# A change to a kernel

A Trainium2 kernel in raw Bass. Each change is traced through the code before it is run; then its result is given, and at the end why.

## The inputs

From the reference program:

~~~python
D_MODEL = 1024
BATCH = 1
SEQ = 1024
DEPTH = 1
DEC_BATCH = 8
DEC_SEQ = 16
PAST_LEN = 256
CHUNK = 64
W_A = D_MODEL // 2
DK = 128
DV = 128
H_A = W_A // DK
W_B = D_MODEL // 2
N_BLK_B = 8
BLK_W_B = W_B // N_BLK_B
CONV_W = 4
RG_C = 8.0
MIX_W = W_A + W_B
IN_COLS = 4 * W_A + 2 * W_B
PEER_HEADS = 8
N_SUBKEYS = 128
N_EXPERTS = N_SUBKEYS * N_SUBKEYS
PEER_TOPK = 16
PEER_DQ = 256
PEER_DHALF = PEER_DQ // 2
PEER_BLOCK = 256
PLE_DIM = 256
EPS = 1e-6
kernel_name = "hgrn2_rglru_peer_streaming_step"
_drawn_inputs = setup_inputs
def setup_inputs(seed: int = 0) -> dict:
    key = jax.random.key(seed)
    ks = jax.random.split(key, 32)
    def nrm(k, shape, s):
        return jax.random.normal(k, shape, jnp.float32) * s
    a0 = jax.random.uniform(ks[13], (DEPTH, W_B), jnp.float32, minval=0.9, maxval=0.999)
    s0 = a0 ** (1.0 / RG_C)
    lam = jnp.log(s0) - jnp.log1p(-s0)
    return {
        "x_prompt": nrm(ks[0], (BATCH, SEQ, D_MODEL), 1.0),
        "x_sample": nrm(ks[1], (DEC_BATCH, DEC_SEQ, D_MODEL), 1.0),
        "state_hgrn": nrm(ks[2], (DEPTH, DEC_BATCH, H_A, DK, DV), 0.5),
        "state_rglru": nrm(ks[3], (DEPTH, DEC_BATCH, W_B), 0.5),
        "state_conv": nrm(ks[4], (DEPTH, DEC_BATCH, CONV_W - 1, W_B), 1.0),
        "p_prompt": nrm(ks[5], (DEPTH, BATCH, SEQ, PLE_DIM), 1.0),
        "p_sample": nrm(ks[6], (DEPTH, DEC_BATCH, DEC_SEQ, PLE_DIM), 1.0),
        "g_mix": 1.0 + nrm(ks[7], (DEPTH, D_MODEL), 0.02),
        "w_in": nrm(ks[8], (DEPTH, D_MODEL, IN_COLS), D_MODEL ** -0.5),
        "lower_bounds": nrm(ks[9], (DEPTH + 1, W_A), 0.1),
        "g_hgrn_norm": 1.0 + nrm(ks[10], (DEPTH, W_A), 0.02),
        "conv_w": nrm(ks[11], (DEPTH, CONV_W, W_B), CONV_W ** -0.5),
        "conv_b": nrm(ks[12], (DEPTH, W_B), 0.01),
        "w_rg_a": nrm(ks[14], (DEPTH, N_BLK_B, BLK_W_B, BLK_W_B), BLK_W_B ** -0.5),
        "b_rg_a": nrm(ks[15], (DEPTH, W_B), 0.01),
        "w_rg_x": nrm(ks[16], (DEPTH, N_BLK_B, BLK_W_B, BLK_W_B), BLK_W_B ** -0.5),
        "b_rg_x": nrm(ks[17], (DEPTH, W_B), 0.01),
        "lambda_rg": lam,
        "w_out": nrm(ks[18], (DEPTH, MIX_W, D_MODEL), MIX_W ** -0.5),
        "g_ffn": 1.0 + nrm(ks[19], (DEPTH, D_MODEL), 0.02),
        "w_peer_q": nrm(ks[20], (DEPTH, D_MODEL, PEER_HEADS * PEER_DQ), D_MODEL ** -0.5),
        "peer_keys": nrm(ks[21], (DEPTH, PEER_HEADS, 2, N_SUBKEYS, PEER_DHALF), PEER_DHALF ** -0.5),
        "peer_u": nrm(ks[22], (DEPTH, N_EXPERTS, D_MODEL), D_MODEL ** -0.5),
        "peer_v": nrm(ks[23], (DEPTH, N_EXPERTS, D_MODEL), PEER_HEADS ** -0.5),
        "g_ple": 1.0 + nrm(ks[24], (DEPTH, D_MODEL), 0.02),
        "w_ple_gate": nrm(ks[25], (DEPTH, D_MODEL, D_MODEL), D_MODEL ** -0.5),
        "w_ple": nrm(ks[26], (DEPTH, PLE_DIM, D_MODEL), PLE_DIM ** -0.5),
        "g_final": 1.0 + nrm(ks[27], (D_MODEL,), 0.02),
    }
def setup_inputs(seed=0):
    import zlib
    import numpy as np
    out = dict(_drawn_inputs(seed))
    spreads = {}
    factors = {'g_hgrn_norm': 3.636,
     'b_rg_a': 22.591,
     'b_rg_x': 8.0,
     'g_ple': 200.0,
     'g_final': 30.2,
     'g_ffn': 3.744}
    for name, (base, spread) in spreads.items():
        noise = np.random.default_rng([zlib.crc32(name.encode()), seed]).standard_normal(out[name].shape)
        drawn = base * np.exp(spread * noise) if base else spread * noise
        out[name] = __import__('jax').numpy.asarray(drawn.astype(out[name].dtype))
    for name, factor in factors.items():
        out[name] = (out[name] * factor).astype(out[name].dtype)
    return out
~~~

## The kernel

This version passes the check below. Parts that the changes do not touch are left out, as marked.

~~~python
import numpy as np
from contextlib import ExitStack
import concourse.bass as bass
from concourse import mybir
F32 = mybir.dt.float32
F32R = mybir.dt.float32r
F16 = mybir.dt.float16
U32 = mybir.dt.uint32
I32 = mybir.dt.int32
ALU = mybir.AluOpType
ACT = mybir.ActivationFunctionType
AX = mybir.AxisListType
D = 1024
KC = D // 128
SEQ, DB, DS = 1024, 8, 16
T = SEQ + DB * DS
NT = T // 128
NPT = SEQ // 128
# ... lines 19 to 22 left out
PH = 8
K = 16
# ... lines 25 to 33 left out
class Order:
    def __init__(self, eng, sem, per=None, i=0, before=0):
        self.eng, self.sem, self.per, self.i, self.n = eng, sem, per, i, 0
        self.before = before
    def did(self, ins):
        ins.then_inc(self.sem, 1)
        self.n += 1
        return self.value()
    def value(self):
        return self.n if self.per is None else self.i * self.per + (self.before + self.n)
    def settle(self):
        self.eng.wait_ge(self.sem, self.value())
    def close(self):
        assert self.per is None or self.n == self.per, (self.n, self.per)
class Program:
    def __init__(self, nc, a, out, ctx):
        self.nc, self.a, self.out, self.ctx = nc, a, out, ctx
        self.h = ctx.enter_context(nc.sbuf_tensor("h", [128, NT, D], F32))
        self.ident = ctx.enter_context(nc.sbuf_tensor("ident", [128, 128], F32))
        self.apart = None
def wait_apart(e, P, sem, value):
    e.wait_ge(sem, value)
# ... lines 56 to 58 left out
def load_and_constants(P):
    nc, a = P.nc, P.a
    zeroed, made = (P.ctx.enter_context(nc.semaphore(x)) for x in ("ident_zeroed", "ident_made"))
    P.h_in = [P.ctx.enter_context(nc.semaphore(f"h_in{i}")) for i in range(NT // 3)]
    P.apart = P.ctx.enter_context(nc.semaphore("apart"))
    with nc.Block() as block:
# ... lines 65 to 70 left out
        def _(e):
            nc.gpsimd.memset(P.ident[:], 0.0).then_inc(zeroed, 1)
# ... lines 73 to 80 left out
def norm_transpose(P, name, gain, xhi, xlo, blocks=False, beside=None, loading=False, plain=None):
    nc = P.nc
    with ExitStack() as ctx:
        sb = lambda n, s, d=F32: ctx.enter_context(nc.sbuf_tensor(f"{name}_{n}", s, d))
# ... lines 85 to 93 left out
        with nc.Block() as block:
# ... lines 95 to 123 left out
            def _(e):
                def mean(i):
                    e.wait_ge(squared, i * 3 + 3)
                    s3 = stat[:, i * 3:i * 3 + 3]
                    nc.vector.tensor_scalar(s3, s3, 1.0 / D, EPS, ALU.mult, ALU.add).then_inc(mean_ready, 1)
# ... lines 129 to 175 left out
NPAR = CW + 4
class ChannelParameters:
    def __init__(self, P):
        nc, self.P = P.nc, P
        sb = lambda n, shape: P.ctx.enter_context(nc.sbuf_tensor(n, shape, F32))
        self.par = sb("par", [128, 4, NPAR])
        self.lbraw = sb("lbraw", [128, 2, 4])
        self.tmp = sb("par_tmp", [128, 6, 4])
        self.par_in, self.par_ready, self.act_par, self.dve_par = (
            P.ctx.enter_context(nc.semaphore(n)) for n in ("par_in", "par_ready", "act_par", "dve_par"))
    def load(self, e):
        nc, a, par, lbraw, par_in = self.P.nc, self.P.a, self.par, self.lbraw, self.par_in
        with nc.allow_non_contiguous_dma(reason="small per-channel vectors"):
            for j, v in ((GN, a["g_hgrn_norm"]), (CB, a["conv_b"]), (BA, a["b_rg_a"]), (BX, a["b_rg_x"]),
                         (SP8, a["lambda_rg"])):
                e.dma_start(par[:, :, j], v[0].rearrange("(i p) -> p i", p=128)).then_inc(par_in, 16)
# ... lines 192 to 197 left out
    def scalar(self, e):
# ... lines 199 to 203 left out
        nc.scalar.activation(tmp[:, 5], tmp[:, 4], ACT.Ln).then_inc(act_par, 1)
    def vector(self, e):
        nc, par, lbraw, tmp = self.P.nc, self.par, self.lbraw, self.tmp
# ... lines 207 to 209 left out
        def link(ins):
            o.did(ins)
            o.settle()
# ... lines 213 to 217 left out
        v.tensor_tensor(tmp[:, 3], tmp[:, 3], par[:, :, SP8], ALU.max).then_inc(dve_par, 1)
        e.wait_ge(act_par, 2)
        link(v.tensor_tensor(tmp[:, 2], tmp[:, 0], tmp[:, 1], ALU.add))
        link(v.reciprocal(tmp[:, 2], tmp[:, 2]))
        link(v.tensor_tensor(par[:, :, LB], tmp[:, 0], tmp[:, 2], ALU.mult))
        link(v.tensor_scalar(par[:, :, LB1], par[:, :, LB], -1.0, 1.0, ALU.mult, ALU.add))
        v.tensor_scalar(tmp[:, 4], tmp[:, 3], 1.0, None, ALU.add).then_inc(dve_par, 1)
        e.wait_ge(act_par, 3)
        link(v.tensor_scalar(tmp[:, 0], tmp[:, 4], 1.0, None, ALU.is_equal))
        link(v.scalar_tensor_tensor(out=tmp[:, 1], in0=tmp[:, 4], scalar=-1.0, in1=tmp[:, 0],
                                    op0=ALU.add, op1=ALU.add))
        link(v.reciprocal(tmp[:, 1], tmp[:, 1]))
        link(v.tensor_tensor(tmp[:, 5], tmp[:, 5], tmp[:, 0], ALU.add))
        link(v.tensor_tensor(tmp[:, 5], tmp[:, 5], tmp[:, 1], ALU.mult))
        link(v.tensor_tensor(tmp[:, 5], tmp[:, 5], tmp[:, 3], ALU.mult))
        link(v.tensor_scalar(tmp[:, 2], par[:, :, SP8], -1.0, 0.0, ALU.mult, ALU.max))
        link(v.tensor_tensor(tmp[:, 2], tmp[:, 2], tmp[:, 5], ALU.add))
        link(v.tensor_scalar(par[:, :, SP8], tmp[:, 2], 8.0, None, ALU.mult))
        link(v.tensor_scalar(par[:, :, NSP8], tmp[:, 2], -8.0, None, ALU.mult))
class InputWeights:
# ... lines 238 to 241 left out
    def load(self, e, n, u):
        e.dma_start(self.raw[:, u], self.w_v[:, :, bass.ds(n * 128, 128)]).then_inc(self.w_in[u], 16)
# ... lines 244 to 246 left out
def project_inputs(P, xhi, xlo, z_dram, loads):
# ... lines 248 to 250 left out
    with ExitStack() as ctx:
        whi = ctx.enter_context(nc.sbuf_tensor("win_hi", [128, 2, KC, 128], F32R))
        wlo = ctx.enter_context(nc.sbuf_tensor("win_lo", [128, 2, KC, 128], F32R))
        zst = ctx.enter_context(nc.sbuf_tensor("z_stage", [128, 2, T], F32))
# ... lines 255 to 257 left out
        hi_done, lo_done, mm_done, z_ready = map(s, ("win_hi_done", "win_lo_done", "z_summed", "z_ready"))
        with nc.Block() as block:
            @block.sync
            def _(e):
# ... lines 262 to 266 left out
                def store(i, u):
                    e.wait_ge(z_ready, (i * 2 + u + 2) * NN)
                    e.dma_start(z_dram[bass.ds(i * 2 + u, 1)].rearrange("a p t -> p (a t)"),
                                zst[:, u]).then_inc(z_out[u], 16)
                P.channels.load(e)
                with e.Fori(0, NB // 2 - 1) as i:
# ... lines 273 to 281 left out
            def _(e):
# ... lines 283 to 295 left out
                with e.Fori(0, NB // 2 - 1) as i:
# ... lines 297 to 305 left out
            def _(e):
# ... lines 307 to 313 left out
                with e.Fori(0, NB // 2 - 1) as i:
# ... lines 315 to 318 left out
            def _(e):
                nc.tensor.sem_inc(mm_done, 2 * NN)
                with e.Fori(0, NB // 2) as i:
# ... lines 322 to 330 left out
def mixers(P, z_dram, cat):
    nc, a, out = P.nc, P.a, P.out
    with ExitStack() as ctx:
        def sb(n, shape, d=F32):
            return ctx.enter_context(nc.sbuf_tensor(f"mx_{n}", shape, d))
        used = []
# ... lines 337 to 350 stand in the diff
        vmask = sb("vmask", [128, DB, 128])
        qdz = sb("qdz", [128, DB * (128 + DS)])
        wg = sb("wg", [128, 2, 128])
        rows_in = sb("rows_in", [128, 128])
        cols_out = sb("cols_out", [128, 128])
        rows_out = sb("rows_out", [36, 128])
        mask_p = sb("mask_p", [128, 128])
        mask_s = sb("mask_s", [128, 128])
# ... lines 359 to 365 stand in the diff
        ps_kd = flat[:, 1536:1536 + T].rearrange("p (t c) -> p t c", c=128)
        ps_ds = flat[:, 0:2048].rearrange("p (c n) -> p c n", n=128)
# ... lines 368 to 397 stand in the diff
        def load_rows(e, i):
            cols = bass.ds(i * 128, 128)
            e.dma_start(rows_in[0:24, :], a["state_conv"][0, :, :, cols].rearrange("b j c -> (b j) c")
                        ).then_inc(in_rows, 16)
            e.dma_start(rows_in[24:32, :], a["state_rglru"][0, :, cols]).then_inc(in_rows, 16)
        def load_wg(e, i):
            for w, src in ((0, a["w_rg_a"]), (1, a["w_rg_x"])):
                for q in range(2):
                    e.dma_start(wg[64 * q:64 * q + 64, w, 64 * q:64 * q + 64],
                                src[0, bass.ds(i * 2 + q, 1)].rearrange("a c d -> c (a d)")).then_inc(in_wg, 16)
        with nc.Block() as block:
            @block.sync
# ... lines 410 to 415 stand in the diff
                for m, value in ((mask_p, 1.0), (mask_s, 1.0), (bmask, 1.0), (scan_mask, 1.0), (att, 0.0), (qdz, 0.0),
# ... lines 417 to 423 stand in the diff
                                                  pattern=[[1, 128]], channel_multiplier=-1))
                for m, pat in ((bmask[:], [[-DS, DB]]),):
                    o.did(nc.gpsimd.affine_select(out=m, in_=m, compare_op=ALU.is_ge, fill=0.0, base=0,
                                                  pattern=pat, channel_multiplier=1))
                o.did(nc.gpsimd.memset(scan_mask[:, 0:SEQ].rearrange("p (c n) -> p c n", n=CH)[:, :, 0:1], 0.0))
                o.did(nc.gpsimd.memset(scan_mask[:, SEQ:T].rearrange("p (c n) -> p c n", n=DS)[:, :, 0:1], 0.0))
                o.settle()
                o.did(nc.gpsimd.memset(mask_p[0:CH, CH:128], 0.0))
                o.did(nc.gpsimd.affine_select(out=mask_s[:].rearrange("p (b r) -> p b r", r=DS),
                                              in_=mask_s[:].rearrange("p (b r) -> p b r", r=DS),
                                              compare_op=ALU.is_ge, fill=0.0, base=0,
                                              pattern=[[-DS, DB], [0, DS]], channel_multiplier=1))
                o.did(nc.gpsimd.affine_select(out=bmask[:], in_=bmask[:], compare_op=ALU.is_ge, fill=0.0,
                                              base=DS - 1, pattern=[[DS, DB]], channel_multiplier=-1))
                o.settle()
# ... lines 439 to 449 stand in the diff
            def _(e):
                nc.sync.sem_inc(stored, NSTORE * 16)
                def unit(i, more):
                    cols = bass.ds(i * 128, 128)
                    if more:
                        e.wait_ge(state_t, i + 1)
                        load_rows(e, i + 1)
                        e.wait_ge(v_t, i + 1)
                        load_v(e, i + 1)
                        e.wait_ge(gates, i + 1)
                        load_wg(e, i + 1)
                        e.wait_ge(kdec_ready, i + 1)
                        load_f(e, i + 1)
                        load_g(e, i + 1)
                    e.wait_ge(st_ready, i + 1)
                    e.dma_start(out["hgrn_p"][0, 0, bass.ds(i, 1)].rearrange("a d v -> d (a v)"),
                                states[:, NCH]).then_inc(stored, 16)
                    e.wait_ge(sn_ready, i + 1)
                    e.dma_start(out["hgrn_s"][0, :, bass.ds(i, 1)].rearrange("b a d v -> d (b a) v"),
# ... lines 469 to 478 stand in the diff
                    e.dma_start(out["conv_p"][0, 0, :, cols], rows_out[0:3, :]).then_inc(stored, 16)
                    e.dma_start(out["conv_s"][0, :, :, cols].rearrange("b j c -> (b j) c"),
                                rows_out[3:27, :]).then_inc(stored, 16)
                    e.dma_start(out["rglru_p"][0, :, cols], rows_out[27:28, :]).then_inc(stored, 16)
# ... lines 483 to 513 stand in the diff
                        f(dst[:].rearrange("p (n w) -> p n w", w=NW), gps[:, at:at + 3, 0:NW], ACT.Sigmoid,
                          bias=cur[:, bias:bias + 1]).then_inc(done, 1)
                    e.wait_ge(sig_r, i + 1)
                    e.wait_ge(exp_cum, i * 2 + 2)
                    f(sf[:], r[:], ACT.Tanh, scale=cur[:, SP8:SP8 + 1]).then_inc(exp_a, 1)
                    e.wait_ge(exp_a, i * 2 + 1)
# ... lines 520 to 547 stand in the diff
                                         cur[:, CB:CB + 1], ALU.mult, ALU.add))
                    e.wait_ge(sig_f, i + 1)
                    v.tensor_scalar(sf[:], sf[:], cur[:, LB1:LB1 + 1], cur[:, LB:LB + 1],
                                    ALU.mult, ALU.add).then_inc(f_ready, 1)
                    e.wait_ge(f_ready, i + 1)
                    link(v.tensor_scalar(zf[:], sf[:], -1.0, 1.0, ALU.mult, ALU.add))
                    for j in range(1, 4):
                        tap = cur[:, CW + j:CW + j + 1]
                        link(v.scalar_tensor_tensor(out=xc[:, PROMPT], in0=xp[:, j:j + SEQ], scalar=tap,
                                                    in1=xc[:, PROMPT], op0=ALU.mult, op1=ALU.add))
                        ins = v.scalar_tensor_tensor(out=by(xc[:, SAMPLE], DS), in0=xs[:, :, j:j + DS], scalar=tap,
                                                     in1=by(xc[:, SAMPLE], DS), op0=ALU.mult, op1=ALU.add)
                        if j < 3:
                            link(ins)
# ... lines 562 to 567 stand in the diff
                    for cols, n in ((PROMPT, CH), (SAMPLE, DS)):
                        c = by(sf[:, cols], n)
                        ins = v.tensor_tensor(by(cum[:, cols], n), c[:, :, n - 1:n].broadcast_to(list(c.shape)), c,
                                              ALU.subtract)
                        if n == DS:
                            ins.then_inc(dl_ready, 1)
# ... lines 574 to 584 stand in the diff
                    o.settle()
                    v.tensor_copy(by(qdz[:], 128 + DS)[:, :, 0:DS], by(zq[:, SAMPLE], DS)).then_inc(qdz_ready, 1)
                    e.wait_ge(v_tok, i + 1)
                    for b in range(DB):
                        ins = v.tensor_scalar(vmask[:, b], vtok[:, NPT], bmask[:, b:b + 1], None, ALU.mult)
                    ins.then_inc(vmask_ready, 1)
                    wait_apart(e, P, att_sum, i + 1)
                    v.copy_predicated(att[:, 0:NPT], mask_p[:].bitcast(I32).rearrange("p (a n) -> p a n", a=1)
                                      .broadcast_to([128, NPT, 128]), ps_att[:, 0:NPT])
                    v.copy_predicated(att[:, NPT], mask_s[:].bitcast(I32), ps_att[:, NPT]).then_inc(att_ready, 1)
                    e.wait_ge(kdec_t, i + 1)
                    v.tensor_copy(kdtok[:], ps_kd).then_inc(kdec_tok, 1)
                    e.wait_ge(exp_a, i * 2 + 2)
                    link(v.tensor_tensor(cum[:], r[:], r[:], ALU.mult))
# ... lines 599 to 605 stand in the diff
                        if c % (NCH // 2) == 0:
                            e.wait_ge(ds_ready, i * 2 + c // (NCH // 2) + 1)
                        ins = v.scalar_tensor_tensor(out=states[:, c + 1], in0=states[:, c], scalar=e1[:, at:at + 1],
                                                     in1=ds_of(c), op0=ALU.mult, op1=ALU.add)
                        if c < NCH - 1:
                            link(ins)
                        else:
                            ins.then_inc(st_ready, 1)
                    e.wait_ge(dss_ready, i + 1)
                    e.wait_ge(in_s, (i + 1) * 16)
                    for b in range(DB):
                        at = SEQ + (b + 1) * DS - 1
                        ins = v.scalar_tensor_tensor(out=snew[:, b], in0=s0[:, b], scalar=e1[:, at:at + 1],
# ... lines 619 to 659 stand in the diff
                    last.then_inc(v_t, 1)
                    e.wait_ge(in_wg, (i + 1) * 64)
                    e.wait_ge(xc_ready, i + 1)
                    e.wait_ge(v_tok, i + 1)
                    for n in range(NN):
                        for w in range(2):
                            last = mm(gps[:, 3 * w + n, 0:NW], wg[:, w], xc[:, n * NW:(n + 1) * NW],
                                      start=True, stop=True)
                    last.then_inc(gates, 1)
                    e.wait_ge(qk_ready, i + 1)
                    e.wait_ge(sig_r, i + 1)
                    for t in range(NT):
                        cols = slice(t * 128, (t + 1) * 128)
                        last = mm(ps_att[:, t], e2[:, cols], zq[:, cols], start=True, stop=True)
# ... lines 674 to 676 left out
                    for t in range(NT):
                        last = tr(ps_kd[:, t], e3[:, t * 128:(t + 1) * 128], P.ident[:])
# ... lines 679 to 681 left out
                    for c in range(NCH):
                        t, half = c // 2, slice(CH * (c % 2), CH * (c % 2) + CH)
                        last = mm(ds_of(c), kdtok[half, t], vtok[half, t], start=True, stop=True)
                        if c % (NCH // 2) == NCH // 2 - 1:
                            last.then_inc(ds_ready, 1)
                    e.wait_ge(vmask_ready, i + 1)
                    for q in range(2):
# ... lines 689 to 694 stand in the diff
                        if t == 4:
                            e.wait_ge(sn_ready, i + 1)
                        mm(ps_o[:, t], att[:, t], vtok[:, t], start=True, stop=False, skip_group_check=True)
                        for q in range(2):
                            half = slice(CH * q, CH * q + CH)
                            mm(ps_o[half, t], zq[:, t * 128 + CH * q:t * 128 + CH * q + CH], states[:, 2 * t + q],
                               start=False, stop=True, skip_group_check=True)
                    mm(ps_o[:, NPT], att[:, NPT], vtok[:, NPT], start=True, stop=False, skip_group_check=True)
                    for b in range(DB):
                        last = mm(ps_o[:, NPT], qdz[:, b * 128:(b + 1) * 128], s0[:, b], start=False,
                                  stop=b == DB - 1, skip_group_check=True)
                    last.then_inc(o_sum, 1)
                    e.wait_ge(oc_ready, i + 1)
                    tr(ps_rows, cols_out[:], P.ident[:]).then_inc(oc_t, 1)
                    e.wait_ge(on_ready, i + 1)
                    for t in range(NT):
                        last = tr(ps_ont[:, t], on[:, t], P.ident[:])
                    last.then_inc(on_t, 1)
        nc.clear_and_free_semaphores(used)
        nc.all_engine_barrier()
def output_projection(P, cat):
    nc = P.nc
    w_v = P.a["w_out"][0].rearrange("(k p) c -> p k c", p=128)
    with ExitStack() as ctx:
        def sb(n, shape, d=F32):
            return ctx.enter_context(nc.sbuf_tensor(f"op_{n}", shape, d))
# ... lines 721 to 726 left out
        whi_done, wlo_done, chi_done, clo_done, summed, added = map(
            s, ("whi", "wlo", "chi", "clo", "summed", "added"))
        with nc.Block() as block:
# ... lines 730 to 736 left out
            def _(e):
                def c_hi(t):
                    nc.scalar.activation(chi[:, t % 3], cat[:, :, t * 128:(t + 1) * 128],
# ... lines 740 to 749 left out
            def _(e):
                def c_lo(t):
                    e.wait_ge(chi_done, t + 1)
                    nc.vector.tensor_tensor(clo[:, t % 3], cat[:, :, t * 128:(t + 1) * 128],
# ... lines 754 to 760 left out
                for t in range(NT):
                    e.wait_ge(summed, t + 1)
                    nc.vector.tensor_tensor(P.h[:, t], po[:, t % 3], P.h[:, t], ALU.add).then_inc(added, 1)
# ... lines 764 to 787 left out
class RouteLoads:
# ... lines 789 to 791 left out
        sb = lambda n, shape: self.ctx.enter_context(nc.sbuf_tensor(f"rs_{n}", shape, F32))
# ... lines 793 to 796 left out
    def load(self, e, n, u):
        for r in range(QR):
            e.dma_start(self.raw[32 * r:32 * r + 32, u], self.w_v[r, :, :, bass.ds(n * 128, 128)]
                        ).then_inc(self.w_in[u], 16)
        e.dma_start(self.kraw[:, u], self.keys[bass.ds(n, 1)].rearrange("a n c -> n (a c)")
# ... lines 802 to 805 left out
    def free(self):
        self.ctx.close()
def route_scores(P, xhi, xlo, sv, si, loads):
    nc = P.nc
    raw, kraw, w_in = loads.raw, loads.kraw, loads.w_in
    with ExitStack() as ctx:
        def sb(n, shape, d=F32):
            return ctx.enter_context(nc.sbuf_tensor(f"rs_{n}", shape, d))
# ... lines 814 to 816 left out
        q = sb("q", [128, T])
# ... lines 818 to 823 left out
        hi_done, lo_done, q_sum, q_ready, k_t, kt_ready, scored, ranked, self_ok = map(
            s, ("hi", "lo", "q_sum", "q_ready", "k_t", "kt", "scored", "ranked", "self"))
        LAST = HP // 2 - 1
        with nc.Block() as block:
# ... lines 828 to 863 left out
            def _(e):
# ... lines 865 to 870 left out
                def rank(i, u):
# ... lines 872 to 878 left out
                    wait_apart(e, P, o.sem, o.value())
# ... lines 880 to 882 left out
                    wait_apart(e, P, o.sem, o.value())
                    for t in range(NT):
                        o.did(v.max(val[t][:, 8:16], rest[:, t]))
                    wait_apart(e, P, o.sem, o.value())
# ... lines 887 to 904 left out
            def _(e):
# ... lines 906 to 908 left out
                with e.Fori(0, HP // 2) as i:
                    for u in range(2):
# ... lines 911 to 913 left out
                        nc.tensor.transpose(pk[:, u * 128:(u + 1) * 128], kraw[:, u], P.ident[:]).then_inc(k_t, 1)
# ... lines 915 to 930 left out
SUB = 32
NSUB = TD // SUB
QUAD = 4
# ... lines 934 to 940 left out
class Gathered:
    def __init__(self, P, ctx):
        nc = P.nc
        sb = lambda n, shape, d=F32: ctx.enter_context(nc.sbuf_tensor(f"ga_{n}", shape, d))
        s = lambda n: ctx.enter_context(nc.semaphore(f"ga_{n}"))
        self.rows = sb("rows", [128, GT, PH * K], U32)
# ... lines 947 to 952 left out
    def fetch(self, nc, table, m, dst, sem):
# ... lines 954 to 956 left out
        ).then_inc(sem, 16)
class OutputLoads:
    def __init__(self, P, ctx, region, w_dram, act_dram):
# ... lines 960 to 965 left out
        sem = lambda n: ctx.enter_context(nc.semaphore(f"eo_{n}"))
        self.wa_in = [sem(f"wa_in{u}") for u in range(2)]
        self.v_in = [sem(f"v_in{u}") for u in range(2)]
    def rows(self, e, g, jj):
# ... lines 970 to 988 left out
def experts(P, xhi, xlo, plain, ga, sv, si_of, region, act_dram, w_dram, after):
    nc = P.nc
    u_v = P.a["peer_u"][0].rearrange("(e x j) d -> x e j d", e=4, j=NK)
    with ExitStack() as ctx:
        def sb(n, shape, d=F32):
            return ctx.enter_context(nc.sbuf_tensor(f"ea_{n}", shape, d))
# ... lines 995 to 1002 left out
        rows = sb("rows", [128, 3, PH * K])
# ... lines 1004 to 1012 left out
        cur = sb("cur", [128, 2, 4, SUB], F16)
# ... lines 1014 to 1025 left out
        made, self_ok, shifted, exped, rows_ready, rows_t, picks_hi, picks_done = map(
            s, ("made", "self", "shifted", "exped", "rows", "rows_t", "picks_hi", "picks_done"))
        cur_ready, onehot_j, scaled_hi, scaled_lo, w_summed, w_ready = map(
# ... lines 1029 to 1047 left out
        with nc.Block() as block:
# ... lines 1049 to 1115 left out
            def _(e):
# ... lines 1117 to 1122 left out
                def gelu(q, r, n):
# ... lines 1124 to 1126 left out
                    nc.scalar.activation(stage[:, u, n * ND_W:(n + 1) * ND_W], pa[:, u, n, 0:ND_W],
                                         ACT.Gelu_apprx_tanh).then_inc(gelued, 1)
                def weights(i, v, q):
                    e.wait_ge(w_out[v], (i + 1) * 16)
                    e.wait_ge(w_summed, (i * 2 + v) * (2 * NB) + q + 1 + 4)
                    dst = wt[:, v, :, q * QUAD:(q + 1) * QUAD].rearrange("p j t -> p t j")
                    nc.scalar.activation(dst, pw[:, q % 2], ACT.Copy, scale=1.0 / G_SCALE).then_inc(w_ready, 1)
# ... lines 1134 to 1139 left out
                def exponentials(i):
                    e.wait_ge(shifted, i + 1)
                    nc.scalar.activation(rows[:, 2], rows[:, 2], ACT.Exp).then_inc(exped, 1)
# ... lines 1143 to 1171 left out
                nc.scalar.activation(ga.dots[:], ga.dots[:], ACT.Gelu_apprx_tanh).then_inc(ga.dots_gelu, 1)
            @block.vector
            def _(e):
# ... lines 1175 to 1194 left out
                def best_sums(o, i):
# ... lines 1196 to 1210 left out
                    wait_apart(e, P, o.sem, o.value())
                    for h in range(PH):
                        o.did(v_.max(best[:, h, 0:8], flat[h]))
                    wait_apart(e, P, o.sem, o.value())
                    for h in range(PH):
                        o.did(v_.max_index(at[:, h, 0:8], best[:, h, 0:8], flat[h]))
                    wait_apart(e, P, o.sem, o.value())
                    for h in range(PH):
                        o.did(v_.match_replace(flat[h], best[:, h, 0:8], flat[h], LOWEST))
                def next_sums(o, i):
                    wait_apart(e, P, o.sem, o.value())
                    for h in range(PH):
                        o.did(v_.max(best[:, h, 8:16], flat[h]))
                    wait_apart(e, P, o.sem, o.value())
# ... lines 1225 to 1292 left out
                def dot(m, r, before, dst):
                    e.wait_ge(fetched[r], before * 16 + 16)
                    v_.tensor_tensor_reduce(out=ring[r], in0=ring[r], in1=plain[:, m % GT], scale=1.0, scalar=0.0,
                                            op0=ALU.mult, op1=ALU.add, accum_out=dst).then_inc(ga.dotted, 1)
# ... lines 1297 to 1307 left out
                def keep_dots(n, per, first):
                    e.wait_ge(ga.dotted, n * per + (first + per))
                    v_.tensor_copy(ga.dots[:, bass.ds(n * per + first, per)], acc[:, 0:per]).then_inc(ga.dots_ready, 1)
# ... lines 1311 to 1318 left out
                PER = 5 * PH + 23
                def dense_picks(o, i, more):
                    e.wait_ge(ga.dots_ready, i + 1)
                    e.wait_ge(picks_done, i + 1)
                    steps = {0: lambda: next_sums(o, i + GT), 2: lambda: subkey(o, 0), 3: lambda: subkey(o, 1),
                             4: lambda: softmax(o, i + GT).then_inc(rows_ready, 1)}
# ... lines 1325 to 1341 left out
                with e.Fori(0, Q_W) as i:
                    m = 0
                    e.wait_ge(ga.dots_ready, i + (ND + 1))
                    for v in range(2):
                        n = i * 2 + v
                        v_.tensor_copy(cur[:, v], picks[:, :, bass.ds(n * SUB, SUB)]).then_inc(cur_ready, 1)
                        e.wait_ge(cur_ready, n + 1)
# ... lines 1349 to 1369 left out
            def _(e):
# ... lines 1371 to 1400 left out
                with e.Fori(0, ND) as i:
                    quad(i * Q_DENSE + GT)
                    quad(i * Q_DENSE + (GT + 1))
                    e.wait_ge(rows_ready, i + 1)
# ... lines 1405 to 1417 left out
def expert_outputs(P, ga, loads):
# ... lines 1419 to 1421 left out
    with ExitStack() as ctx:
        def sb(n, shape, d=F32):
            return ctx.enter_context(nc.sbuf_tensor(f"eo_{n}", shape, d))
# ... lines 1425 to 1434 left out
        HELD = ND // 2
        SEQ = tuple(x for t in range(HELD) for x in (t, HELD + t))
# ... lines 1437 to 1452 left out
        with nc.Block() as block:
# ... lines 1454 to 1460 left out
            def _(e):
                def rows(g, jj):
# ... lines 1463 to 1499 left out
            def _(e):
# ... lines 1501 to 1521 left out
                def add(g, t, q):
# ... lines 1523 to 1526 left out
                    v.tensor_tensor(h_t, part[:, q], h_t, ALU.add).then_inc(added, 1)
# ... lines 1528 to 1531 left out
                def gather(g, u, c):
# ... lines 1533 to 1536 left out
                    v.scalar_tensor_tensor(out=h_t, in0=ring[:, m % RING], scalar=share[:, m:m + 1], in1=h_t,
                                           op0=ALU.mult, op1=ALU.add).then_inc(gathered, 1)
# ... lines 1539 to 1551 left out
                def body(g, u, last):
                    if u == 0:
                        e.wait_ge(gathered, g * PER_G + GT)
                        v.tensor_copy(share[:], ga.weight[:, bass.ds(g * PER_G, 2 * PER_G)]).then_inc(shared, 1)
# ... lines 1556 to 1601 left out
class EmbeddingLoads:
    QW = D // 4
# ... lines 1604 to 1607 left out
        sb = lambda n, shape: ctx.enter_context(nc.sbuf_tensor(f"ie_{n}", shape, F32))
# ... lines 1609 to 1625 left out
def input_embedding(P, xhi, xlo, loads):
# ... lines 1627 to 1629 left out
    NQT, PER = D // QW, 2
    SPLITS = NB // PER
    with ExitStack() as ctx:
        def sb(n, shape, d=F32):
            return ctx.enter_context(nc.sbuf_tensor(f"ie_{n}", shape, d))
# ... lines 1635 to 1648 left out
        with nc.Block() as block:
# ... lines 1650 to 1662 left out
            def _(e):
# ... lines 1664 to 1676 left out
                for q in range(NQT):
                    for t in range(NT):
# ... lines 1679 to 1684 left out
                        nc.scalar.activation(gate[:, n % 3], pg[:, n % 3, 0:QW], ACT.Sigmoid).then_inc(gated, 1)
# ... lines 1686 to 1696 left out
            def _(e):
# ... lines 1698 to 1710 left out
                for q in range(NQT):
                    cols = slice(QW * q, QW * q + QW)
                    for t in range(NT):
# ... lines 1714 to 1720 left out
                        v.tensor_tensor(P.h[:, t, cols], P.h[:, t, cols], gate[:, n % 3], ALU.add).then_inc(added, 1)
# ... lines 1722 to 1759 left out
def build(nc, a, out):
    assert TG == NW
    with ExitStack() as ctx:
        P = Program(nc, a, out, ctx)
# ... lines 1764 to 1767 left out
        P.channels = ChannelParameters(P)
# ... lines 1769 to 1780 left out
        with nc.sbuf_tensor("cat", [128, KC, T], F32) as cat:
            mixers(P, z_dram, cat)
            output_projection(P, cat)
        with nc.sbuf_tensor("region", [128, REGION], F32) as region, ExitStack() as held:
# ... lines 1785 to 1829 left out
~~~

## The check

Each version is built for the chip and then run in the instruction-level simulator with its race detector on. The run must end, and the outputs must be finite and agree with the reference within bounds. A version can fail by a data race, a semaphore race, a deadlock, NaN or inf, wrong values, a read of memory that it has not written, or a refusal by the build. The simulator fills memory that was never written with NaN and refuses most reads of bytes that still belong to an earlier tile. The race detector takes semaphore waits and drains, with what follows from them, as order. Queue order serves between TensorE's matmuls and transposes, except in the row-tile case below; on another engine it does not order a compute instruction's write after an earlier compute instruction's read, whatever the distance. It also counts as data races, when nothing orders them, two engines on one PSUM bank and 32-partition quadrant, reads included; two matmuls from different row tiles of one tiling mode into one bank and quadrant; and two Pool instructions in which different Q7 cores both read or both write the same 16 partitions, the cores being counted from each operand's start partition. A wait on an engine's compute instruction covers its earlier compute instructions. Most reads of SBUF or PSUM bytes last written under another tensor's name are refused, padding included.

## Change 1, to the kernel above

~~~diff
--- before.py
+++ after.py
@@ -337,14 +337,15 @@
         def s(n):
             used.append(nc.alloc_semaphore(f"mx_{n}"))
             return used[-1]
-        zq, zf, zv, zg, zy = (sb(n, [128, T]) for n in ("zq", "zf", "zv", "zg", "zy"))
-        xp = sb("xp", [128, SEQ + 3])
-        xs = sb("xs", [128, DB, DS + 3])
-        sf, sq, cum, e1, e2, e3, xc, r, ig = (sb(n, [128, T]) for n in (
-            "sf", "sq", "cum", "e1", "e2", "e3", "xc", "r", "ig"))
+        zf, zv, zg, zy = (sb(n, [128, T]) for n in ("zf", "zv", "zg", "zy"))
+        zq_two, xc_two = sb("zq", [128, 2, T]), sb("xc", [128, 2, T])
+        xp_two, xs_two = sb("xp", [128, 2, SEQ + 3]), sb("xs", [128, 2, DB, DS + 3])
+        sf, sq, cum, e1, e2, e3, r, ig = (sb(n, [128, T]) for n in (
+            "sf", "sq", "cum", "e1", "e2", "e3", "r", "ig"))
         gs = sb("gs", [128, T])
         scan_mask = sb("scan_mask", [128, T])
-        vtok, kdtok, att, on = (sb(n, [128, NT, 128]) for n in ("vtok", "kdtok", "att", "on"))
+        vtok, kdtok, att = (sb(n, [128, NT, 128]) for n in ("vtok", "kdtok", "att"))
+        on = kdtok
         states = sb("states", [128, NCH + 1, 128])
         s0 = sb("s0", [128, DB, 128])
         snew = sb("snew", [128, DB, 128])
@@ -359,7 +360,7 @@
         bmask = sb("bmask", [128, DB])
         rs = sb("rs", [128, NT])
         par = P.channels.par
-        cur = sb("cur", [128, NPAR])
+        cur_two = sb("cur", [128, 2, NPAR])
         gps = ctx.enter_context(nc.psum_tensor("mx_ps", [128, 8, 512], F32))
         flat = gps[:].rearrange("p b n -> p (b n)")
         ps_v = flat[:, 0:T].rearrange("p (t c) -> p t c", c=128)
@@ -368,30 +369,31 @@
         ds_of = lambda c: ps_ds[:, (c % 2) * (NCH // 2) + c // 2]
         ps_dss = flat[:, 2048:3072].rearrange("p (c n) -> p c n", n=128)
         ps_att, ps_o, ps_ont = ps_v, ps_kd, ps_v
-        ps_state = gps[:, 6, 0:128]
+        ps_states = [gps[:, 6, 0:128], gps[:, 6, 256:384]]
         ps_rows = gps[:, 6, 128:256]
         PROMPT, SAMPLE = slice(0, SEQ), slice(SEQ, T)
         def by(x, n):
             return x.rearrange("p (c n) -> p c n", n=n)
-        consts, in_f, in_q, in_v, in_g, in_y, in_x, in_s, in_rows, in_wg = map(s, (
-            "consts", "in_f", "in_q", "in_v", "in_g", "in_y", "in_x", "in_s", "in_rows", "in_wg"))
+        consts, in_f, in_v, in_g, in_y, in_s, in_rows, in_wg = map(s, (
+            "consts", "in_f", "in_v", "in_g", "in_y", "in_s", "in_rows", "in_wg"))
+        in_q, in_x = [s("in_q0"), s("in_q1")], [s("in_x0"), s("in_x1")]
         def z_of(i, c):
             return z_dram[bass.ds(i + 4 * c, 1)].rearrange("a p t -> p (a t)")
         def load_z(e, dst, i, c, sem):
-            e.dma_start(dst[:], z_of(i, c)).then_inc(sem, 16)
+            e.dma_start(dst, z_of(i, c)).then_inc(sem, 16)
         def load_f(e, i):
-            load_z(e, zf, i, 1, in_f)
+            load_z(e, zf[:], i, 1, in_f)
         def load_q(e, i):
-            load_z(e, zq, i, 0, in_q)
+            load_z(e, zq_two[:, i % 2], i, 0, in_q[i % 2])
         def load_v(e, i):
-            load_z(e, zv, i, 2, in_v)
+            load_z(e, zv[:], i, 2, in_v)
         def load_g(e, i):
-            load_z(e, zg, i, 3, in_g)
+            load_z(e, zg[:], i, 3, in_g)
         def load_y(e, i):
-            load_z(e, zy, i, 5, in_y)
+            load_z(e, zy[:], i, 5, in_y)
         def load_x(e, i):
-            e.dma_start(xp[:, 3:], z_of(i, 4)[:, PROMPT]).then_inc(in_x, 16)
-            e.dma_start(xs[:, :, 3:], by(z_of(i, 4)[:, SAMPLE], DS)).then_inc(in_x, 16)
+            e.dma_start(xp_two[:, i % 2, 3:], z_of(i, 4)[:, PROMPT]).then_inc(in_x[i % 2], 16)
+            e.dma_start(xs_two[:, i % 2, :, 3:], by(z_of(i, 4)[:, SAMPLE], DS)).then_inc(in_x[i % 2], 16)
         def load_s(e, i):
             e.dma_start(s0[:], a["state_hgrn"][0, :, bass.ds(i, 1)].rearrange("b a d v -> d (b a) v")
                         ).then_inc(in_s, 16)
@@ -410,6 +412,8 @@
             def _(e):
                 for load in (load_f, load_x, load_v, load_q, load_g, load_s, load_y):
                     load(e, 0)
+                load_x(e, 1)
+                load_q(e, 1)
             @block.gpsimd
             def _(e):
                 o = Order(e, consts)
@@ -417,7 +421,7 @@
                                  (wg, 0.0), (rows_in, 0.0), (cols_out, 0.0)):
                     o.did(nc.gpsimd.memset(m[:], value))
                 o.did(nc.gpsimd.memset(states[:, 0], 0.0))
-                o.did(nc.gpsimd.memset(xp[:, 0:3], 0.0))
+                o.did(nc.gpsimd.memset(xp_two[:, :, 0:3], 0.0))
                 o.settle()
                 for m in (mask_p, mask_s):
                     o.did(nc.gpsimd.affine_select(out=m[:], in_=m[:], compare_op=ALU.is_ge, fill=0.0, base=0,
@@ -439,11 +443,11 @@
         (stored, cur_ready, all_used, sig_f, sig_q, sig_g, sig_r, sig_i, f_ready, ln_f, cum_ready, dl_ready,
          exp_cum, exp_dl, exp_a, qk_ready, kdec_ready, v_t, kdec_t, v_tok, kdec_tok, vmask_ready, ds_ready, dss_ready,
          st_ready, sn_ready, att_sum, att_ready, qdz_ready, o_sum, o_sq, ms_ready, rms_root, on_ready, on_t,
-         state_t, xc_ready, silu_g, gates, va_ready, sqrt_b, gelu_y, oc_ready, oc_t, rows_ready, self_ok) = (s(n) for n in (
+         state_t, sf_used, e3_used, xc_ready, silu_g, gates, va_ready, sqrt_b, gelu_y, oc_ready, oc_t, rows_ready, self_ok) = (s(n) for n in (
              "stored", "cur", "used", "sig_f", "sig_q", "sig_g", "sig_r", "sig_i", "f", "ln_f", "cum", "dl",
              "exp_cum", "exp_dl", "exp_a", "qk", "kdec", "v_t", "kdec_t", "v_tok", "kdec_tok", "vmask", "ds", "dss",
              "st", "sn", "att_sum", "att", "qdz", "o_sum", "o_sq", "ms", "rms_root", "on", "on_t",
-             "state_t", "xc", "silu_g", "gates", "va", "sqrt_b", "gelu_y", "oc", "oc_t", "rows", "self"))
+             "state_t", "sf_used", "e3_used", "xc", "silu_g", "gates", "va", "sqrt_b", "gelu_y", "oc", "oc_t", "rows", "self"))
         NSTORE = 6
         with nc.Block() as block:
             @block.sync
@@ -469,10 +473,12 @@
                                 snew[:]).then_inc(stored, 16)
                     if more:
                         e.wait_ge(o_sum, i + 1)
-                        load_q(e, i + 1)
+                        if i + 2 < 4:
+                            load_q(e, i + 2)
                         load_s(e, i + 1)
                         e.wait_ge(oc_ready, i + 1)
-                        load_x(e, i + 1)
+                        if i + 2 < 4:
+                            load_x(e, i + 2)
                         e.wait_ge(gelu_y, i + 1)
                         load_y(e, i + 1)
                     e.wait_ge(rows_ready, i + 1)
@@ -483,31 +489,37 @@
                     e.dma_start(out["rglru_s"][0, :, cols], rows_out[28:36, :]).then_inc(stored, 16)
                 load_rows(e, 0)
                 load_wg(e, 0)
-                with e.Fori(0, 3) as i:
-                    unit(i, True)
-                unit(3, False)
+                for i in range(4):
+                    unit(i, i < 3)
                 e.wait_ge(stored, 5 * NSTORE * 16)
             @block.scalar
             def _(e):
                 f = nc.scalar.activation
-                with e.Fori(0, 4) as i:
-                    e.wait_ge(all_used, i + 1)
+                def head(i):
                     e.wait_ge(in_f, (i + 1) * 16)
+                    if i > 0:
+                        e.wait_ge(sf_used, i)
                     f(sf[:], zf[:], ACT.Sigmoid).then_inc(sig_f, 1)
-                    e.wait_ge(in_q, (i + 1) * 16)
-                    f(sq[:], zq[:], ACT.Sigmoid).then_inc(sig_q, 1)
+                    e.wait_ge(in_q[i % 2], (i // 2 + 1) * 16)
+                    f(sq[:], zq_two[:, i % 2], ACT.Sigmoid).then_inc(sig_q, 1)
                     e.wait_ge(in_g, (i + 1) * 16)
+                    if i > 0:
+                        e.wait_ge(e3_used, i)
                     f(e3[:], zg[:], ACT.Sigmoid).then_inc(sig_g, 1)
+                    e.wait_ge(f_ready, i + 1)
+                    f(cum[:], sf[:], ACT.Ln).then_inc(ln_f, 1)
+                head(0)
+                for i in range(4):
+                    cur = cur_two[:, i % 2]
                     e.wait_ge(v_t, i + 1)
                     f(vtok[:], ps_v, ACT.Copy).then_inc(v_tok, 1)
-                    e.wait_ge(f_ready, i + 1)
-                    f(cum[:], sf[:], ACT.Ln).then_inc(ln_f, 1)
                     e.wait_ge(cum_ready, i + 1)
                     f(e1[:], sf[:], ACT.Exp).then_inc(exp_cum, 1)
                     f(e2[:], sf[:], ACT.Exp, scale=-1.0).then_inc(exp_cum, 1)
                     e.wait_ge(dl_ready, i + 1)
                     e.wait_ge(silu_g, i + 1)
                     f(e3[:], cum[:], ACT.Exp).then_inc(exp_dl, 1)
+                    e.wait_ge(all_used, i + 1)
                     e.wait_ge(cur_ready, i + 1)
                     e.wait_ge(gates, i + 1)
                     for dst, at, bias, done in ((r, 0, BA, sig_r), (ig, 3, BX, sig_i)):
@@ -520,28 +532,30 @@
                     f(r[:], r[:], ACT.Exp, scale=cur[:, NSP8:NSP8 + 1]).then_inc(exp_a, 1)
                     e.wait_ge(va_ready, i + 1)
                     f(sf[:], sf[:], ACT.Sqrt).then_inc(sqrt_b, 1)
+                    if i + 1 < 4:
+                        head(i + 1)
                     e.wait_ge(o_sum, i + 1)
-                    f(cum[:].rearrange("p (t c) -> p t c", c=128), ps_o, ACT.Square).then_inc(o_sq, 1)
+                    e.wait_ge(oc_ready, i + 1)
+                    f(r[:].rearrange("p (t c) -> p t c", c=128), ps_o, ACT.Square).then_inc(o_sq, 1)
                     e.wait_ge(ms_ready, i + 1)
                     f(rs[:], rs[:], ACT.Sqrt).then_inc(rms_root, 1)
                     e.wait_ge(in_y, (i + 1) * 16)
-                    f(sq[:], zy[:], ACT.Gelu_apprx_tanh).then_inc(gelu_y, 1)
+                    f(ig[:], zy[:], ACT.Gelu_apprx_tanh).then_inc(gelu_y, 1)
             @block.vector
             def _(e):
                 v = nc.vector
                 nc.vector.sem_inc(all_used, 1)
-                PER = 40
-                with e.Fori(0, 4) as i:
-                    o = Order(e, self_ok, PER, i)
-                    def link(ins):
-                        o.did(ins)
-                        o.settle()
-                    e.wait_ge(all_used, i + 1)
-                    v.tensor_copy(cur[:], par[:, bass.ds(i, 1)].rearrange("p a n -> p (a n)")).then_inc(cur_ready, 1)
+                o = Order(e, self_ok)
+                def link(ins):
+                    o.did(ins)
+                    o.settle()
+                def head(i):
+                    zq, xc, xp, xs, cur = (x[:, i % 2] for x in (zq_two, xc_two, xp_two, xs_two, cur_two))
+                    v.tensor_copy(cur, par[:, i]).then_inc(cur_ready, 1)
                     e.wait_ge(cur_ready, i + 1)
                     e.wait_ge(state_t, i + 1)
-                    e.wait_ge(in_x, (i + 1) * 32)
-                    link(v.tensor_copy(xs[:, :, 0:3], ps_state[:, 0:24].rearrange("p (b j) -> p b j", j=3)))
+                    e.wait_ge(in_x[i % 2], (i // 2 + 1) * 32)
+                    link(v.tensor_copy(xs[:, :, 0:3], ps_states[i % 2][:, 0:24].rearrange("p (b j) -> p b j", j=3)))
                     link(v.tensor_scalar(xc[:, PROMPT], xp[:, 0:SEQ], cur[:, CW:CW + 1], cur[:, CB:CB + 1],
                                          ALU.mult, ALU.add))
                     link(v.tensor_scalar(by(xc[:, SAMPLE], DS), xs[:, :, 0:DS], cur[:, CW:CW + 1],
@@ -562,6 +576,8 @@
                         else:
                             ins.then_inc(xc_ready, 1)
                     e.wait_ge(xc_ready, i + 1)
+                def main(i):
+                    zq, xc, xp, xs, cur = (x[:, i % 2] for x in (zq_two, xc_two, xp_two, xs_two, cur_two))
                     e.wait_ge(ln_f, i + 1)
                     v.tensor_tensor_scan(sf[:], scan_mask[:], cum[:], 0.0, ALU.mult, ALU.add).then_inc(cum_ready, 1)
                     e.wait_ge(cum_ready, i + 1)
@@ -574,11 +590,11 @@
                         else:
                             o.did(ins)
                     e.wait_ge(sig_q, i + 1)
-                    link(v.tensor_tensor(zq[:], zq[:], sq[:], ALU.mult))
+                    link(v.tensor_tensor(zq, zq, sq[:], ALU.mult))
                     e.wait_ge(sig_g, i + 1)
                     v.tensor_tensor(gs[:], zg[:], e3[:], ALU.mult).then_inc(silu_g, 1)
                     e.wait_ge(exp_cum, i * 2 + 2)
-                    o.did(v.tensor_tensor(zq[:], zq[:], e1[:], ALU.mult))
+                    o.did(v.tensor_tensor(zq, zq, e1[:], ALU.mult))
                     v.tensor_tensor(e2[:], zf[:], e2[:], ALU.mult).then_inc(qk_ready, 1)
                     e.wait_ge(exp_dl, i + 1)
                     v.tensor_tensor(e3[:], zf[:], e3[:], ALU.mult).then_inc(kdec_ready, 1)
@@ -599,7 +615,7 @@
                     v.scalar_tensor_tensor(out=sf[:], in0=cum[:], scalar=1.0, in1=sf[:],
                                            op0=ALU.add, op1=ALU.mult).then_inc(va_ready, 1)
                     e.wait_ge(sig_i, i + 1)
-                    link(v.tensor_tensor(ig[:], ig[:], xc[:], ALU.mult))
+                    link(v.tensor_tensor(ig[:], ig[:], xc, ALU.mult))
                     e.wait_ge(stored, (i + 1) * NSTORE * 16)
                     for c in range(NCH):
                         at = (c + 1) * CH - 1
@@ -619,41 +635,54 @@
                                                      in1=ps_dss[:, b], op0=ALU.mult, op1=ALU.add)
                     ins.then_inc(sn_ready, 1)
                     e.wait_ge(sqrt_b, i + 1)
-                    link(v.tensor_tensor(ig[:], ig[:], sf[:], ALU.mult))
+                    v.tensor_tensor(ig[:], ig[:], sf[:], ALU.mult).then_inc(sf_used, 1)
+                    e.wait_ge(sf_used, i + 1)
                     first_a, first_b = by(r[:, SAMPLE], DS)[:, :, 0], by(ig[:, SAMPLE], DS)[:, :, 0]
-                    link(v.tensor_tensor(e3[:, 0:DB], first_a, ps_state[:, 24:32], ALU.mult))
-                    link(v.tensor_tensor(first_b, first_b, e3[:, 0:DB], ALU.add))
+                    link(v.tensor_tensor(e3[:, 0:DB], first_a, ps_states[i % 2][:, 24:32], ALU.mult))
+                    v.tensor_tensor(first_b, first_b, e3[:, 0:DB], ALU.add).then_inc(e3_used, 1)
+                    e.wait_ge(e3_used, i + 1)
                     link(v.memset(first_a, 0.0))
-                    link(v.tensor_tensor_scan(xc[:], r[:], ig[:], 0.0, ALU.mult, ALU.add))
+                    link(v.tensor_tensor_scan(xc, r[:], ig[:], 0.0, ALU.mult, ALU.add))
                     o.did(v.tensor_copy(cols_out[:, 0:3], xp[:, SEQ:SEQ + 3]))
                     o.did(v.tensor_copy(cols_out[:, 3:27].rearrange("p (b j) -> p b j", j=3), xs[:, :, DS:DS + 3]))
                     o.did(v.tensor_copy(cols_out[:, 27:28], xc[:, SEQ - 1:SEQ]))
                     v.tensor_copy(cols_out[:, 28:36], by(xc[:, SAMPLE], DS)[:, :, DS - 1]).then_inc(oc_ready, 1)
+                def tail(i):
+                    zq, xc, xp, xs, cur = (x[:, i % 2] for x in (zq_two, xc_two, xp_two, xs_two, cur_two))
                     e.wait_ge(o_sq, i + 1)
-                    link(v.tensor_reduce(rs[:], cum[:].rearrange("p (t c) -> p t c", c=128), AX.X, ALU.add))
+                    link(v.tensor_reduce(rs[:], r[:].rearrange("p (t c) -> p t c", c=128), AX.X, ALU.add))
                     v.tensor_scalar(rs[:], rs[:], 1.0 / 128, EPS, ALU.mult, ALU.add).then_inc(ms_ready, 1)
                     e.wait_ge(rms_root, i + 1)
                     link(v.reciprocal(rs[:], rs[:]))
                     v.tensor_tensor(on[:], ps_o, rs[:].rearrange("p (t a) -> p t a", a=1).broadcast_to([128, NT, 128]),
                                     ALU.mult).then_inc(on_ready, 1)
                     e.wait_ge(gelu_y, i + 1)
-                    link(v.tensor_tensor(cat[:, bass.ds(i + 4, 1)].rearrange("p a t -> p (a t)"), xc[:], sq[:],
+                    link(v.tensor_tensor(cat[:, i + 4], xc, ig[:],
                                          ALU.mult))
                     e.wait_ge(oc_t, i + 1)
                     v.tensor_copy(rows_out[:], ps_rows[0:36]).then_inc(rows_ready, 1)
                     e.wait_ge(on_t, i + 1)
                     e.wait_ge(stored, (i + 1) * NSTORE * 16)
-                    v.scalar_tensor_tensor(out=cat[:, bass.ds(i, 1)].rearrange("p a t -> p (a t)"),
+                    v.scalar_tensor_tensor(out=cat[:, i],
                                            in0=flat[:, 0:T], scalar=cur[:, GN:GN + 1], in1=gs[:],
                                            op0=ALU.mult, op1=ALU.mult).then_inc(all_used, 1)
-                    o.close()
+                head(0)
+                for i in range(4):
+                    main(i)
+                    if i + 1 < 4:
+                        head(i + 1)
+                    tail(i)
             @block.tensor
             def _(e):
                 mm, tr = nc.tensor.matmul, nc.tensor.transpose
-                with e.Fori(0, 4) as i:
+                def state_rows(i):
+                    e.wait_ge(in_rows, (i + 1) * 32)
+                    e.wait_ge(all_used, max(i, 1))
+                    tr(ps_states[i % 2], rows_in[:], P.ident[:]).then_inc(state_t, 1)
+                state_rows(0)
+                for i in range(4):
+                    zq, xc = zq_two[:, i % 2], xc_two[:, i % 2]
                     e.wait_ge(all_used, i + 1)
-                    e.wait_ge(in_rows, (i + 1) * 32)
-                    tr(ps_state, rows_in[:], P.ident[:]).then_inc(state_t, 1)
                     e.wait_ge(in_v, (i + 1) * 16)
                     for t in range(NT):
                         last = tr(ps_v[:, t], zv[:, t * 128:(t + 1) * 128], P.ident[:])
@@ -689,6 +718,8 @@
                         last = mm(ps_dss[:, 4 * q:4 * q + 4].rearrange("p b n -> p (b n)"), kdtok[:, NPT],
                                   vmask[:, 4 * q:4 * q + 4].rearrange("p b n -> p (b n)"), start=True, stop=True)
                     last.then_inc(dss_ready, 1)
+                    if i + 1 < 4:
+                        state_rows(i + 1)
                     e.wait_ge(st_ready, i + 1)
                     e.wait_ge(qdz_ready, i + 1)
                     for t in range(NPT):
~~~

### Trace

1. Hunks in order.
- 337: `zq`, `xc`, `xp`, `xs` gain a slot dimension of 2; `on` becomes the tensor `kdtok`.
- 359: `cur` becomes `cur_two`.
- 368: `ps_states` at bank 6 columns 0:128 and 256:384, `ps_rows` stays at 128:256; `in_q`, `in_x` split per slot.
- 410: sync preloads x and q for unit 1.
- 417: memset covers both `xp_two` slots.
- 439: new semaphores `sf_used`, `e3_used`.
- 469, 483, 520: sync unrolled, q and x loaded two ahead; scalar `head(i+1)` placed after the Sqrt; its `all_used` wait moves down to the gate sigmoids.
- 520: Square writes `r`, Gelu writes `ig`, after a new `oc_ready` wait; vector split into `head`, `main`, `tail`, its `all_used` wait removed.
- 562 to 619: slot names; `sf_used`, `e3_used` incremented; order `main(i)`, `head(i+1)`, `tail(i)`.
- tensor: `state_rows(i+1)` issued after `dss_ready`.

2. Space. Growth per partition: 4608 + 4608 + 4108 + 608 bytes plus `cur`, less 4608 for `on`, about 9.4 KB. The whole total cannot be formed from the printed lines. `on = kdtok` is one tensor under one name, shape [128, 9, 128] in both uses.

3. Loads and counts. `in_q[i % 2]` waits (i//2+1)*16: units 0, 1, 2, 3 need 16, 16, 32, 32. Slot 0 is reloaded in unit 0 after `e.wait_ge(o_sum, 1)`, which follows the tensor reads of `zq`, and through `qdz_ready` the vector reads and scalar's `sig_q`. `load_x(2)` follows `oc_ready` 1, which covers the copies out of `xp` and `xs` in `main(0)`. `load_f(i+1)` follows `kdec_ready`, as before. Each semaphore has one load group in flight, so these close.

4. Scalar `head(i+1)` writes `sf`, `sq`, `e3`, `cum`. Is each earlier reader finished? For i=0: `sf_used` 1 comes from `ig*sf`, the last vector read of `sf`, and covers the earlier vector reads of `sq` and `cum`. `e3_used` 1 follows the last vector use of `e3[:, 0:DB]`; the tensor transposes of `e3` precede it through `kdec_t`. `cum` is written after `f_ready` 2. The reduce in `tail` now reads `r`, so `cum` is free.

5. Deadlock? Scalar `head(1)` needs `f_ready` 2 from vector `head(1)`, which needs `sig_f` 2 and `state_t` 2. `sig_f` 2 needs `sf_used` 1 from `main(0)`. `state_rows(1)` needs `in_rows` 64, loaded after `state_t` 1, and `all_used` 1, pre-incremented. `load_f(1)` needs only `state_t`, `v_t`, `gates`, `kdec_ready` at 1. `o_sum` 1 needs `st_ready`, `sn_ready` from `main(0)`. For i=2, `state_rows(3)` needs `all_used` 3 from `tail(1)`, already past. No cycle appears.

6. `r` and `ig` reuse. Square into `r` follows `oc_ready` i+1, which covers the scan that reads `r` and `ig`; the Gelu into `ig` comes later on the same queue. The next gate sigmoids follow `all_used` i+2 from the last instruction of `tail(i)`. Both directions hold.

7. `on` in `kdtok`. The `on` write follows `rms_root`, hence `o_sum`, which covers the tensor reads of `kdtok`. The next `kdtok` copy follows `kdec_t` i+2, which on the tensor queue comes after `on_t` i+1 and after `all_used` i+2. Ordered.

8. Bank 6, transpose of `state_rows(i+1)`. It writes columns 256:384 for i=0 on all 128 partitions. The Trainium skill, page "PSUM — Partial Sum Buffer", states that two engines on one bank and quadrant collide even at disjoint columns. Which vector accesses to bank 6 lie near it? `main(0)` runs `v.tensor_tensor(e3[:, 0:DB], first_a, ps_states[0][:, 24:32], ALU.mult)`, on 128 partitions.
- Is the write after the read? `state_rows(1)` waits only on `in_rows` 64 and `all_used` 1, and the latest vector wait printed before it is `vmask_ready` 1; lines 674 to 681 are left out in part. The read comes after `e.wait_ge(dss_ready, 1)` on the vector queue, and `dss_ready` is incremented by the matmul just before the transpose. Any tensor wait placed before the `dss_ready` matmul that covered the read would be a cycle, and the only waits between that matmul and the transpose are the two printed. So no.
- Is the read after the write? Between `dss_ready` and the read, vector waits on `in_s` 16, `sqrt_b` 1 and `sf_used` 1. `in_s` 16 is the preload. `sqrt_b` 1 comes from scalar, whose latest tensor wait is `gates` 1, and from `va_ready`, an earlier vector instruction. On the vector queue `state_t` 2 is waited on only in `head(1)`, after `main(0)`. So no.
The tensor write and the vector read of bank 6, same quadrants, are unordered. The pair recurs for i=1 (write 0:128, read 256+24:256+32) and i=2.

9. Other bank 6 pairs. The `ps_rows` transpose follows `oc_ready` 1. Vector `head(1)` reads `ps_states[1][:, 0:24]` right after that increment, waiting on `cur_ready` 2, `state_t` 2 and `in_x[1]` 32, none of which follows `oc_t` 1. The transpose waits on nothing later than `oc_ready` 1. That is a second unordered pair in bank 6. The `rows_out` copy in `tail(0)` against `state_rows(2)` is closed by `all_used` 2.

10. `gs` and `e1` on the removed waits. Scalar writes `e1` after `cum_ready` i+2, which covers `main(i)`. In `main(i+1)` vector writes `gs`, last read by the `all_used` instruction of `tail(i)`; vector no longer waits on `all_used`. Before the `gs` write it waits on `ln_f`, `cum_ready` i+2 and `sig_q`, `sig_g`; `cum_ready` i+2 is a later vector instruction, so the wait covers the read. `cur_two` slot (i+1)%2 was last read in `tail(i-1)` and by scalar before `sqrt_b` i; the waits of `main(i)` cover these.

11. Weighing. Counts, aliases and progress close in steps 3 to 7 and 10. The space total stays unformed, with modest growth. Steps 8 and 9 give tensor writes and vector reads of bank 6 with no semaphore path either way, independent of schedule. The earliest is `state_rows(1)` against the `ps_states[0][:, 24:32]` read in unit 0. The forecast is a data race on a PSUM bank.

Verdict before the run: it fails with a data race (chance of passing: 4 in 100).

### Result

The version failed with a data race.

~~~text
PsumBankConflict: PSUM bank conflict (core 0): DVE READ(mx_ps) and the earlier PE WRITE(mx_ps) both use PSUM bank 6, partitions 0-31, and nothing orders them: the earlier instruction is PE instruction #1853 and engine DVE is only synchronized with PE instructions through #1852.
Prior Instruction I-1671 :  PE Matmult wait:S[mx_used]>=1 out=[dt.float32@mx_ps_set+3328:[[4096, 128], [1, 128]]] in=[dt.float32@ident_set:[[128, 128], [1, 128]], dt.float32@mx_rows_in_set:[[128, 128], [1, 128]]] start_tensor_calc=True stop_tensor_calc=True is_transpose=True tile_size=(128, 128) tile_position=(0, 0)  update:S[mx_state_t]++1
Current Instruction I-1150 : DVE TensorTensor wait:S[mx_sf_used]>=1 out=[dt.float32@mx_e3_set:[[1152, 128], [1, 8]]] in=[dt.float32@mx_r_set+1024:[[1152, 128], [16, 8]], dt.float32@mx_ps_set+3096:[[4096, 128], [1, 8]]] op=AluOpType.mult  update:S[mx_self]++1
~~~

## Trying a fix

Step 8 found this: PE instruction #1853, waiting `mx_used` 1, transposes state rows to offset 3328 (bank 6, column 256), while the DVE read at 3096 (column 24) shares the bank. Step 9's pair needs mending too; alternating state and row results between banks 6 and 7 separates both.

~~~diff
--- before.py
+++ after.py
@@ -370,6 +370,6 @@
         ps_dss = flat[:, 2048:3072].rearrange("p (c n) -> p c n", n=128)
         ps_att, ps_o, ps_ont = ps_v, ps_kd, ps_v
-        ps_states = [gps[:, 6, 0:128], gps[:, 6, 256:384]]
-        ps_rows = gps[:, 6, 128:256]
+        ps_states = [gps[:, 6, 0:128], gps[:, 7, 0:128]]
+        ps_rows = [gps[:, 6, 128:256], gps[:, 7, 128:256]]
         PROMPT, SAMPLE = slice(0, SEQ), slice(SEQ, T)
         def by(x, n):
@@ -661,5 +661,5 @@
                                          ALU.mult))
                     e.wait_ge(oc_t, i + 1)
-                    v.tensor_copy(rows_out[:], ps_rows[0:36]).then_inc(rows_ready, 1)
+                    v.tensor_copy(rows_out[:], ps_rows[i % 2][0:36]).then_inc(rows_ready, 1)
                     e.wait_ge(on_t, i + 1)
                     e.wait_ge(stored, (i + 1) * NSTORE * 16)
@@ -737,5 +737,5 @@
                     last.then_inc(o_sum, 1)
                     e.wait_ge(oc_ready, i + 1)
-                    tr(ps_rows, cols_out[:], P.ident[:]).then_inc(oc_t, 1)
+                    tr(ps_rows[i % 2], cols_out[:], P.ident[:]).then_inc(oc_t, 1)
                     e.wait_ge(on_ready, i + 1)
                     for t in range(NT):
~~~

`state_rows(i+1)` now writes the bank that `main(i)` does not read, and its `all_used` wait covers `tail(i-1)`. The `ps_rows[i % 2]` transpose follows `oc_ready`, which covers that bank's state reads, and `head(i+1)` reads the other bank. The printed layouts end at bank 5, so bank 7 looks free; its use in a left-out line is the smaller risk. A fault elsewhere in the split hidden by this one is the larger. Counts and SBUF space are unchanged. Chance of passing: 87 in 100.

The patched version passed the check.

The run confirms that the patched version has no conflict left that the check sees; it was not run on a chip. The patch cures the fault and keeps the early transpose and the whole split, at the price of bank 7. "The printed layouts end at bank 5" is false: `ps_states` and `ps_rows` lay in bank 6. That bank 7 was free was a guess about left-out lines, which the pass bears out.

## Why change 1 failed

The deciding rule is in the message and in the Trainium skill, page "PSUM — Partial Sum Buffer": engines are kept apart per bank and quadrant, so disjoint columns do not separate them. Before the change, the transpose opened each trip behind `all_used` i+1.

On a chip (not run), an overlap in time would, by that page, raise `PSUM_COLLISION` and can give the reader wrong data.

The trace in hindsight. Step 8 decided it, testing both directions of order. Step 7 rested on the place of the `kdec_t` increment, which lies in left-out lines; step 8 bypassed the left-out tensor waits by its cycle argument. The space total left unformed in step 2 is settled: the kernel built and ran, and the patched version adds no SBUF tensor. The pair of step 9 stays unreported, since the first run stopped earlier; alternating `ps_states` and `ps_rows` between the banks addresses it in the patched version.

To carry over. When software pipelining moves a TensorE write earlier and double-buffers its PSUM target by columns, compute the bank of each slot and look for a semaphore path, either way, to every VectorE or ScalarE access of that bank and quadrant. Two column ranges of one bank serve as two buffers only where semaphores order the two engines' accesses to a shared quadrant.
